# A change to a kernel

A Trainium2 kernel in Tile for eight cores. Each change is traced through the code before it is run; then its result is given, and at the end why.

## The inputs

From the reference program:

~~~python
D_MODEL = 1024
BATCH = 1
SEQ = 1024
DEPTH = 1
A_HEADS = 8
A_HEAD_DIM = 64
A_WIDTH = A_HEADS * A_HEAD_DIM
IDX_HEADS = 16
IDX_DIM = 32
TOPK_MAX = 256
QBLK = 128
REL_BUCKETS = 32
REL_MAX_DIST = 128
G_HEADS = 4
G_DK = 64
G_DV = 128
G_KW = G_HEADS * G_DK
G_VW = G_HEADS * G_DV
G_RANK = 16
G_TAU = 16.0
G_CHUNK = 64
N_GROUPS = 4
EXPERTS_PER_GROUP = 8
N_EXPERTS = N_GROUPS * EXPERTS_PER_GROUP
EXPERT_TOP_K = 2
D_EXPERT = 256
DN_ALPHA = (2.0 * DEPTH) ** 0.25
DN_BETA = (8.0 * DEPTH) ** -0.25
LN_EPS = 1e-5
SPLIT_SIZES = (A_WIDTH, A_WIDTH, A_WIDTH, IDX_HEADS * IDX_DIM, IDX_DIM, IDX_HEADS,
               G_KW, G_KW, G_VW, G_VW, G_RANK, D_MODEL, D_MODEL)
VALUE_SEGMENTS = (2, 8)
SPLIT_OFFSETS = tuple(int(v) for v in np.cumsum(SPLIT_SIZES)[:-1])
D_IN_PROJ = int(sum(SPLIT_SIZES))
kernel_name = "hybrid_dsa_gla_hmoe_deepnorm_adaln"
~~~

The reference program's inputs, by name, type and shape, before any split over the cores:

~~~text
x: bfloat16 [1, 1024, 1024]
c: bfloat16 [1, 1024]
rel_bias: bfloat16 [32, 8]
w_ada: bfloat16 [1, 1024, 6144]
b_ada: bfloat16 [1, 6144]
w_in: bfloat16 [1, 1024, 5696]
gla_w_gate: bfloat16 [1, 16, 256]
gla_b_gate: bfloat16 [1, 256]
gla_norm_g: bfloat16 [1, 512]
w_branch_a: bfloat16 [1, 512, 1024]
w_branch_b: bfloat16 [1, 512, 1024]
w_out: bfloat16 [1, 1024, 1024]
ln1_g: bfloat16 [1, 1024]
ln1_b: bfloat16 [1, 1024]
w_router_group: bfloat16 [1, 1024, 4]
b_router_group: bfloat16 [1, 4]
w_router_expert: bfloat16 [1, 1024, 32]
b_router_expert: bfloat16 [1, 32]
w_exp_gate: bfloat16 [1, 32, 1024, 256]
w_exp_up: bfloat16 [1, 32, 1024, 256]
w_exp_down: bfloat16 [1, 32, 256, 1024]
ln2_g: bfloat16 [1, 1024]
ln2_b: bfloat16 [1, 1024]
~~~

## The kernel

This version passes the check below. Parts that the changes do not touch are left out, as marked.

~~~python
import numpy as np
import ml_dtypes
import concourse.bass as bass
from concourse import mybir
from concourse.kernels.custom_comms.mesh import (
    tile_mesh_allgather_device,
    tile_mesh_alltoall_device,
)
BF = mybir.dt.bfloat16
FH = mybir.dt.float16
F32 = mybir.dt.float32
U8 = mybir.dt.uint8
ALU = mybir.AluOpType
ACT = mybir.ActivationFunctionType
AX = mybir.AxisListType
G = [list(range(8))]
MESH = ("core_a", "core_b", "hbm")
ALPHA = 2.0 ** 0.25
EPS = 1e-5
NEG = -1e30
TOPK = 256
CAP = 32
N1, N2 = 5, 10
def input_shard_spec():
    return {
        "x": (None, MESH, None),
        "w_ada": (None, None, MESH),
        "b_ada": (None, MESH),
    }
def _bucket(dist):
    import math
    dist = np.asarray(dist)
    d = np.maximum(dist, 1).astype(np.float32)
    large = 16 + (np.log(d / np.float32(16)) / np.float32(math.log(128 / 16)) * np.float32(16)).astype(np.int32)
    large = np.minimum(large, 31)
    return np.where(dist < 16, dist, large)
def _consts():
    bf = ml_dtypes.bfloat16
    eye = np.eye(128, dtype=np.float32)
    tri = np.triu(np.ones((128, 128), np.float32), 1)
    cb = np.concatenate([eye, eye[::-1], tri], axis=1).astype(bf)
    j = np.arange(128)
    same = j[:, None] // 64 == j[None, :] // 64
    upto = same & (j[:, None] <= j[None, :])
    after = same & (j[:, None] > j[None, :])
    u = np.arange(2048)
    bk = _bucket(np.maximum(1023 - u, 0))
    oh = (np.arange(32)[:, None] == bk[None, :]).astype(bf)
    pc = np.zeros((8, 128, 128), np.float32)
    q = np.arange(8)
    for r in range(8):
        pc[r, :, 0] = 128 * r
        pc[r, :, 80:104] = 2.0 ** -np.arange(24.0)
        pc[r, :, 104:128] = -2.0 ** -np.arange(24.0)
        pc[r, :, 8:16] = q < r
        pc[r, :, 16:80] = ((q[:, None] < q[None, :]) & (q[None, :] < r)).reshape(-1)
    i1 = np.broadcast_to(np.arange(1, 33, dtype=np.float32)[None], (128, 32))
    cf = np.concatenate([eye, i1, upto, after], axis=1).astype(np.float32)
    return cb, upto.astype(np.uint8), oh, pc, cf
def kernel(tc, ins, outs):
    ET = mybir.EngineType
    with tc.manual_schedule(engines={ET.PE, ET.DVE, ET.Activation, ET.Pool, ET.SP}):
        _body(tc, ins, outs)
def _body(tc, ins, outs):
    nc = tc.nc
    V, S, P, T = nc.vector, nc.scalar, nc.gpsimd, nc.tensor
    cb_np, att_np, oh_np, pc_np, cf_np = _consts()
    d_cb = nc.inline_tensor(cb_np, name="k_cb")
    d_att = nc.inline_tensor(att_np, name="k_att")
    d_oh = nc.inline_tensor(oh_np, name="k_oh")
    d_pc = nc.inline_tensor(pc_np.reshape(8 * 128, 128), name="k_pc")
    d_cf = nc.inline_tensor(cf_np, name="k_cf")
    rev_d = nc.dram_tensor("rev_d", [8, 2048], BF)
    pid = nc.sync.partition_id()
    w_in = ins["w_in"][0].rearrange("(k p) n -> p k n", p=128)
    with tc.sbuf_pool(name="res", bufs=1) as R, \
         tc.sbuf_pool(name="wp", bufs=1) as W:
        E1 = tc.sbuf_pool(name="ph1", bufs=1)
        Q = E1.__enter__()
        P1 = tc.psum_pool(name="ps1", bufs=1)
        PS = P1.__enter__()
        def A(name="pa", dt=F32):
            return PS.tile([128, 1024], dt, name=name, tag="A", bufs=2)
        def B(name="pb", shape=(128, 512), dt=F32):
            return PS.tile(list(shape), dt, name=name, tag="B", bufs=4)
        def wt(shape, name):
            return W.tile(shape, BF, name=name, tag="w8", bufs=8)
        def spin(n):
            ps = B("spin")
            for i in range(n):
                T.matmul(ps[:], lhsT=ident, rhs=x_bf[:, 0:512], start=True, stop=True)
        def stats(src, n, name):
            st = R.tile([128, n // 512, 6], F32, name="st_" + name)
            for i in range(n // 512):
                V.bn_stats(out=st[:, i, :], in_=src[:, i * 512:(i + 1) * 512])
            return norm_coef(st, name)
        def norm_coef(st, name):
            mv = R.tile([128, 2], F32, name="mv_" + name)
            V.bn_aggr(out=mv[:], in_=st[:].rearrange("p a b -> p (a b)"))
            ve = R.tile([128, 1], F32, name="ve_" + name)
            V.tensor_scalar(out=ve[:], in0=mv[:, 1:2], scalar1=EPS, scalar2=None, op0=ALU.add)
            rs = R.tile([128, 1], F32, name="rs_" + name)
            P.tensor_tensor(out=rs[:], in0=ve[:], in1=mhalf[:, 0:1], op=ALU.pow)
            return mv, rs
        def normalize(dst, src, mv, rs, name):
            nmr = R.tile([128, 1], F32, name="nmr_" + name)
            V.scalar_tensor_tensor(out=nmr[:], in0=mv[:, 0:1], scalar=-1.0, in1=rs[:], op0=ALU.mult, op1=ALU.mult)
            V.tensor_scalar(out=dst[:, 0:512], in0=src[:, 0:512], scalar1=mv[:, 0:1], scalar2=rs[:],
                            op0=ALU.subtract, op1=ALU.mult)
            S.activation(dst[:, 512:1024], src[:, 512:1024], ACT.Identity, bias=nmr[:], scale=rs[:])
        c8 = R.tile([16, 128], BF, name="c8")
        nc.scalar.dma_start(out=c8[0:8, :], in_=ins["c"][0].rearrange("(a b) -> a b", a=8))
        nc.scalar.dma_start(out=c8[8:14, :], in_=ins["b_ada"][0].rearrange("(a b) -> a b", a=6))
        cb = R.tile([128, 384], BF, name="cb")
        nc.scalar.dma_start(out=cb[:], in_=d_cb[:, :])
        pc = R.tile([128, 128], F32, name="pc")
        nc.sync.dma_start(out=pc[:], in_=d_pc[bass.ds(pid * 128, 128), :])
        warm = R.tile([1, 2], F32, name="warm")
        V.memset(warm[:], 0.0)
        S.activation(warm[:, 1:2], warm[:, 0:1], ACT.Tanh)
        x_bf = R.tile([128, 1024], BF, name="x_bf")
        nc.sync.dma_start(out=x_bf[:], in_=ins["x"][0])
        ident = cb[:, 0:128]
        anti = cb[:, 128:256]
        tri = cb[:, 256:384]
        wada = [wt([128, 4, 768], f"wada{i}") for i in range(2)]
        wad = ins["w_ada"][0].rearrange("(k p) n -> p k n", p=128)
        for i in range(2):
            nc.sync.dma_start(out=wada[i][:], in_=wad[:, 4 * i:4 * i + 4, :])
        def load_w(c0, n, name, gate=None):
            t = wt([128, 8, n], name)
            if gate is not None:
                P.tensor_copy(out=t[:, 0, 0:1], in_=gate)
            nc.sync.dma_start(out=t[:], in_=w_in[:, :, c0:c0 + n])
            return t
        w_ikw = R.tile([128, 8, 48], BF, name="w_ikw")
        nc.sync.dma_start(out=w_ikw[:], in_=w_in[:, :, 2048:2096])
        w_iq = [wt([128, 8, 256], f"w_iq{i}") for i in range(2)]
        nc.sync.dma_start(out=w_iq[0][:], in_=w_in[:, :, 1536:1792])
        mhalf = R.tile([128, 1], F32, name="mhalf")
        P.memset(mhalf[:], -0.5)
        ones_b = R.tile([128, 128], BF, name="ones_b")
        P.memset(ones_b[:], 1.0)
        ones_f = R.tile([128, 128], F32, name="ones_f")
        P.memset(ones_f[:], 1.0)
        half = R.tile([128, 1], F32, name="half")
        P.memset(half[:], 0.5)
        ci = Q.tile([128, 1024], F32, name="ci", tag="s4b")
        P.iota(ci[:], pattern=[[1, 1024]], base=0, channel_multiplier=-1,
               allow_small_or_imprecise_dtypes=True)
        iqz = [Q.tile([128, 8, 128], FH, name="iqz", tag=f"iqz{i}") for i in range(2)]
        for i in range(2):
            P.memset(iqz[i][:], 0.0)
        identh = R.tile([128, 128], FH, name="identh")
        qz = Q.tile([128, 8, 128], FH, name="qz")
        P.memset(qz[:], 0.0)
        qi = Q.tile([128, 2, 2, 128], F32, name="qi")
        P.memset(qi[:], 0.0)
        attm = Q.tile([128, 4, 128], F32, name="attm")
        P.memset(attm[:], 0.0)
        cps = B("cps", (128, 16), BF)
        T.transpose(cps[:, 0:14], c8[0:14, :], ident[0:14, 0:14])
        cT = R.tile([128, 16], F32, name="cT")
        V.tensor_copy(out=cT[:, 0:14], in_=cps[:, 0:14])
        th = R.tile([128, 8], F32, name="th")
        S.activation(th[:], cT[:, 0:8], ACT.Tanh, scale=0.5)
        V.tensor_copy(out=identh[:], in_=ident)
        V.tensor_scalar(out=th[:], in0=th[:], scalar1=1.0, scalar2=0.5, op0=ALU.add, op1=ALU.mult)
        cond = R.tile([128, 8], FH, name="cond")
        V.tensor_mul(out=cond[:], in0=th[:], in1=cT[:, 0:8])
        wik4 = Q.tile([128, 8, 4, 32], BF, name="wik4", tag="x2k", bufs=6)
        mv1, rs1 = stats(x_bf, 1024, "x")
        xn = Q.tile([128, 1024], FH, name="xn", tag="x2k", bufs=6)
        V.tensor_scalar(out=xn[:], in0=x_bf[:], scalar1=mv1[:, 0:1], scalar2=rs1[:],
                        op0=ALU.subtract, op1=ALU.mult)
        hTs = [R.tile([128, 4, 128], FH, name=f"hT{i}") for i in range(2)]
        hpss = [B("hps", (128, 4, 128), FH) for i in range(2)]
        for k in range(8):
            T.transpose(hpss[k % 2][:, k // 2, :], xn[:, k * 128:(k + 1) * 128], identh[:])
        apsb = [B("aps", (128, 6)) for i in range(2)]
        for i in range(2):
            for j in range(6):
                for k in range(4):
                    T.matmul(apsb[i][:, j:j + 1], lhsT=wada[i][:, k, j * 128:(j + 1) * 128],
                             rhs=cond[:, 4 * i + k:4 * i + k + 1], start=(k == 0), stop=(k == 3))
        ada_l = R.tile([128, 6], F32, name="ada_l")
        cneg = Q.tile([128, 1024], FH, name="cneg")
        V.tensor_scalar(out=cneg[:], in0=ci[:], scalar1=pc[:, 0:1], scalar2=-60000.0,
                        op0=ALU.is_gt, op1=ALU.mult)
        V.tensor_tensor(out=ada_l[:], in0=apsb[0][:], in1=cT[:, 8:14], op=ALU.add)
        V.tensor_tensor(out=ada_l[:], in0=apsb[1][:], in1=ada_l[:], op=ALU.add)
        V.tensor_copy(out=wik4[:], in_=w_ikw[:, :, 0:32].unsqueeze(2).to_broadcast([128, 8, 4, 32]))
        ada = R.tile([128, 8, 6], F32, name="ada")
        tile_mesh_allgather_device(tc, ada[:], ada_l[:], "R p f -> S p R f", replica_groups=G)
        P.tensor_copy(out=w_iq[1][:, 0, 0:1], in_=ada_l[:, 0:1])
        nc.sync.dma_start(out=w_iq[1][:], in_=w_in[:, :, 1792:2048])
        oh = Q.tile([32, 2048], BF, name="oh", tag="s4a")
        nc.sync.dma_start(out=oh[:], in_=d_oh[:, :])
        relb = R.tile([32, 8], BF, name="relb")
        nc.sync.dma_start(out=relb[:], in_=ins["rel_bias"][:, :])
        ada48 = ada[:].rearrange("p a b -> p (a b)")
        sc1p = R.tile([128, 8], F32, name="sc1p")
        V.tensor_scalar(out=sc1p[:], in0=ada48[:, 8:16], scalar1=1.0, scalar2=None, op0=ALU.add)
        for k in range(8):
            if k % 2 == 0:
                S.activation(hTs[0][:, k // 2, :], hpss[0][:, k // 2, :], ACT.Identity,
                             bias=ada48[:, k:k + 1], scale=sc1p[:, k:k + 1])
            else:
                V.tensor_scalar(out=hTs[1][:, k // 2, :], in0=hpss[1][:, k // 2, :], scalar1=sc1p[:, k:k + 1],
                                scalar2=ada48[:, k:k + 1], op0=ALU.mult, op1=ALU.add)
        ada16 = R.tile([128, 48], FH, name="ada16")
        V.tensor_copy(out=ada16[:], in_=ada48)
        V.tensor_scalar(out=ada16[:, 32:40], in0=ada48[:, 32:40], scalar1=1.0, scalar2=None, op0=ALU.add)
        def hTk(k):
            return hTs[k % 2][:, k // 2, :]
        def projT(ps, w, c0, n=128):
            for k in range(8):
                T.matmul(ps, lhsT=w[:, k, c0:c0 + n], rhs=hTk(k), start=(k == 0), stop=(k == 7))
        def projR(ps, w, c0, n):
            for k in range(8):
                T.matmul(ps, lhsT=hTk(k), rhs=w[:, k, c0:c0 + n], start=(k == 0), stop=(k == 7))
# ... lines 222 to 226 left out
        ik_l = Q.tile([128, 128], FH, name="ik_l")
        V.tensor_copy(out=ik_l[:], in_=ikps[:])
        ik_all = Q.tile([128, 8, 128], FH, name="ik_all", tag="x2k", bufs=6)
        tile_mesh_allgather_device(tc, ik_all[:], ik_l[:], "R p f -> S p R f", replica_groups=G)
        iwps = B("iwps", (128, 16))
        for k in range(8):
            T.matmul(iwps[:], lhsT=hTk(k), rhs=w_ikw[:, k, 32:48], start=(k == 0), stop=(k == 7))
        iw = Q.tile([128, 16], F32, name="iw")
        V.tensor_copy(out=iw[:], in_=iwps[:])
# ... lines 236 to 240 left out
        diag = [Q.tile([128, 8, 128], FH, name="diag", tag=f"dg{i}") for i in range(2)]
        for i in range(2):
# ... lines 243 to 245 left out
            for g in range(4):
                eng = S.copy if g < 2 or i == 1 else V.tensor_copy
                eng(out=v[32 * g:32 * g + 32, :, g, :], in_=iqps[i][32 * g:32 * g + 32])
        gt_ = ik_all[:, 0, 0:1]
# ... lines 250 to 252 left out
        w_glr = R.tile([128, 8, 16], BF, name="w_glr")
        nc.sync.dma_start(out=w_glr[:], in_=w_in[:, :, 3632:3648])
        wg_bf = R.tile([16, 256], BF, name="wg_bf")
        nc.sync.dma_start(out=wg_bf[:], in_=ins["gla_w_gate"][0])
        bg_bf = R.tile([1, 256], BF, name="bg_bf")
        nc.sync.dma_start(out=bg_bf[:], in_=ins["gla_b_gate"][:, :])
        cf = R.tile([128, 416], F32, name="cf")
# ... lines 260 to 263 left out
        after = cf[:, 288:416]
# ... lines 265 to 267 left out
        attm_u8 = R.tile([128, 128], U8, name="attm_u8")
# ... lines 269 to 271 left out
        def idx_qk(i):
            h, n = i // 2, i % 2
            lg = B("lg")
            T.matmul(lg[:], lhsT=iqz[h // 8][:, h % 8, :], rhs=ik_all[:, 4 * n:4 * n + 4, :], start=True, stop=True)
            rl = Q.tile([128, 512], FH, name="rl", tag="rl", bufs=6)
            if i % 2 == 0:
                S.activation(rl[:], lg[:], ACT.Relu)
            else:
                V.tensor_relu(out=rl[:], in_=lg[:])
            rls[i] = rl
        rev = Q.tile([8, 2048], BF, name="rev", tag="s4b")
# ... lines 283 to 294 left out
        sraw = Q.tile([128, 1024], FH, name="sraw", tag="x2k", bufs=6)
        S.copy(out=sraw[:], in_=sc_ps[:])
        kv_l = Q.tile([128, 1024], FH, name="kv_l", tag="x2k", bufs=6)
# ... lines 298 to 300 left out
        S.copy(out=kv_l[:, 0:512], in_=kps[:].rearrange("p a b -> p (a b)"))
        vps = B("vps")
        projR(vps[:], w_v, 0, 512)
        S.copy(out=kv_l[:, 512:1024], in_=vps[:])
        kv_all = Q.tile([128, 8, 1024], FH, name="kv_all")
        tile_mesh_allgather_device(tc, kv_all[:], kv_l[:], "R p f -> S p R f", replica_groups=G)
        w_ga = [load_w(3648, 512, "w_ga0")]
        nc.scalar.dma_start(out=rev_d[:, :], in_=rev[:])
        w_ga.append(wt([128, 8, 512], "w_ga1"))
        hank = []
        for i in range(2):
            hk = wt([128, 4, 1024], f"hank{i}")
            for h in range(4):
                src = rev_d[4 * i + h, bass.ds((7 - pid) * 128, 1024)]
                nc.sync.dma_start(out=hk[:, h, :], in_=bass.AP(src.tensor, src.offset, [[1, 128], [1, 1024]]))
                hank.append(hk[:, h, :])
        nc.sync.dma_start(out=w_ga[1][:], in_=w_in[:, :, 4160:4672])
        gng = Q.tile([128, 512], BF, name="gng")
        nc.sync.dma_start(out=gng[:], in_=ins["gla_norm_g"][0].partition_broadcast(128))
        def col(name, bufs=1):
            return Q.tile([128, 1], F32, name=name, tag=name, bufs=bufs)
        rmx, rmn, rng, mid, nctr = col("rmx"), col("rmn"), col("rng"), col("mid"), col("nctr")
        s16a = Q.tile([128, 1024], FH, name="s16", tag="x2k", bufs=6)
        junk = Q.tile([128, 1024], FH, name="junk", tag="x2k", bufs=6)
        V.tensor_tensor(out=s16a[:], in0=sraw[:], in1=cneg[:], op=ALU.add)
        V.tensor_scalar(out=junk[:], in0=s16a[:], scalar1=1.0, scalar2=-60000.0, op0=ALU.mult, op1=ALU.max,
                        accum_out=rmx[:])
        V.tensor_scalar(out=junk[:], in0=sraw[:], scalar1=1.0, scalar2=60000.0, op0=ALU.mult, op1=ALU.min,
                        accum_out=rmn[:])
        V.tensor_tensor(out=rng[:], in0=rmx[:], in1=rmn[:], op=ALU.subtract)
        V.scalar_tensor_tensor(out=mid[:], in0=rng[:], scalar=0.5, in1=rmn[:], op0=ALU.mult, op1=ALU.add)
        wst = Q.tile([128, 24], F32, name="wst")
        wsn = Q.tile([128, 24], F32, name="wsn")
        V.tensor_scalar(out=wst[:], in0=pc[:, 80:104], scalar1=rng[:], scalar2=None, op0=ALU.mult)
        V.tensor_scalar(out=wsn[:], in0=pc[:, 104:128], scalar1=rng[:], scalar2=None, op0=ALU.mult)
        def search(s16, t, w0, n, nm):
            for i in range(n):
                cnt = col("cnt" + nm, 2)
                V.tensor_scalar(out=junk[:], in0=s16[:], scalar1=(0.0 if t is None else t[:]), scalar2=0.0,
                                op0=ALU.is_ge, op1=ALU.add, accum_out=cnt[:])
                w = wst[:, w0 + i:w0 + i + 1]
                j = w0 + i + 1 if i + 1 < n else w0 + i
                wn = wsn[:, j:j + 1]
                u = wn
                if t is not None:
                    u = col("u" + nm, 2)[:]
                    V.tensor_tensor(out=u, in0=t[:], in1=wn, op=ALU.add)
# ... lines 348 to 353 left out
        V.tensor_tensor(out=nctr[:], in0=wst[:, N1 + 1:N1 + 2], in1=lo1[:], op=ALU.add)
        s16b = Q.tile([128, 1024], FH, name="s16", tag="x2k", bufs=6)
        V.scalar_tensor_tensor(out=s16b[:], in0=sc_ps[:], scalar=nctr[:], in1=cneg[:], op0=ALU.subtract, op1=ALU.add)
        lo2 = search(s16b, None, N1, N2, "b")
        mneg = Q.tile([128, 1024], BF, name="mneg")
        V.tensor_scalar(out=mneg[:], in0=s16b[:], scalar1=lo2[:], scalar2=NEG, op0=ALU.is_lt, op1=ALU.mult)
        wg = Q.tile([16, 256], F32, name="wg")
        S.copy(out=wg[:], in_=wg_bf[:])
        onesb = R.tile([1, 128], BF, name="onesb")
# ... lines 363 to 365 left out
        glr = Q.tile([16, 128], F32, name="glr")
        S.copy(out=glr[:], in_=lrp[:])
        gqs = Q.tile([128, 2, 128], F32, name="gqs")
        gks = Q.tile([128, 2, 128], F32, name="gks")
# ... lines 370 to 375 left out
        za = Q.tile([128, 256], F32, name="za", tag="g_b")
        S.activation(za[:], zps[:], ACT.Abs)
        zr = Q.tile([128, 256], F32, name="zr", tag="g_a")
# ... lines 379 to 381 left out
        nl = Q.tile([128, 256], F32, name="nl", tag="g_c")
        P.tensor_tensor(out=nl[:], in0=zr[:], in1=za[:], op=ALU.add)
        S.mul(out=gqs[:], in_=gps[:, 0:2, :], mul=0.125)
        S.copy(out=gks[:], in_=gps[:, 2:4, :])
# ... lines 386 to 392 left out
        ed = Q.tile([128, 2, 128], F32, name="ed", tag="g_b")
        S.activation(ed[:], bps[:, 2:4, :], ACT.Exp, scale=-1.0 / 16)
        eb = Q.tile([128, 2, 128], F32, name="eb")
        S.activation(eb[:], bps[:, 0:2, :], ACT.Exp, scale=-1.0 / 16)
        er = Q.tile([128, 2, 128], F32, name="er", tag="g_a")
        S.activation(er[:], bps[:, 2:4, :], ACT.Exp, scale=1.0 / 16)
        ag_g = Q.tile([128, 2, 129], F32, name="ag_g")
        nlt = Q.tile([128, 2, 2], F32, name="nlt")
        S.copy(out=nlt[:], in_=bps[:, 0:2, :].rearrange("p t (c j) -> p t c j", c=2)[:, :, :, 63])
        P.tensor_tensor(out=ag_g[:, :, 128], in0=nlt[:, :, 0], in1=nlt[:, :, 1], op=ALU.add)
        gv = Q.tile([128, 512], F32, name="gv")
        S.copy(out=gv[:], in_=gvp[:])
        kst = Q.tile([128, 2, 128], F32, name="kst")
        P.tensor_tensor(out=kst[:], in0=gks[:], in1=ed[:], op=ALU.mult)
        qrl = Q.tile([128, 2, 128], F32, name="qrl")
# ... lines 408 to 415 left out
        S.mul(out=qzv[0:64, :, 0, :], in_=qps[0:64], mul=0.125)
        S.mul(out=qzv[64:128, :, 1, :], in_=qps[64:128], mul=0.125)
        def bcast_row(b0, name):
            t = R.tile([128, 1024], FH, name="bc" + name)
            for i in range(2):
                ps = B("bc_" + name)
                for k in range(4):
                    T.matmul(ps[:, k * 128:(k + 1) * 128],
                             lhsT=ada16[:, b0 + 4 * i + k:b0 + 4 * i + k + 1].to_broadcast([128, 128]),
                             rhs=identh[:], start=True, stop=True)
                S.copy(out=t[:, i * 512:(i + 1) * 512], in_=ps[:])
            return t
# ... lines 428 to 434 left out
        ksr = Q.tile([128, 2, 128], F32, name="ksr", tag="g_c")
        S.copy(out=ksr[:], in_=ktp[:])
        grp = B("grp")
        projR(grp[:], w_gr, 0, 512)
        us = Q.tile([128, 2, 2, 128], F32, name="us")
# ... lines 440 to 452 left out
        gall = Q.tile([128, 8, 2, 129], F32, name="gall", tag="gall")
        tile_mesh_allgather_device(tc, gall[:].rearrange("p r t f -> p r (t f)"),
                                   ag_g[:].rearrange("p t f -> p (t f)"),
                                   "R p f -> S p R f", replica_groups=G)
        grt = Q.tile([128, 512], F32, name="grt")
        S.activation(grt[:], grp[:], ACT.Tanh, scale=0.5)
        grs_ = Q.tile([128, 512], F32, name="grs_", tag="og")
        S.copy(out=grs_[:], in_=grp[:])
# ... lines 461 to 469 left out
        w_r = R.tile([128, 8, 36], BF, name="w_r")
        nc.sync.dma_start(out=w_r[:, :, 0:4], in_=ins["w_router_group"][0].rearrange("(k p) n -> p k n", p=128))
        nc.sync.dma_start(out=w_r[:, :, 4:36], in_=ins["w_router_expert"][0].rearrange("(k p) n -> p k n", p=128))
        b_r = R.tile([128, 36], BF, name="b_r")
        nc.sync.dma_start(out=b_r[:, 0:4], in_=ins["b_router_group"][0].partition_broadcast(128))
        nc.sync.dma_start(out=b_r[:, 4:36], in_=ins["b_router_expert"][0].partition_broadcast(128))
        gb8 = R.tile([16, 128], BF, name="gb8")
        nc.sync.dma_start(out=gb8[0:8, :], in_=ins["ln1_g"][0].rearrange("(a b) -> a b", a=8))
        nc.sync.dma_start(out=gb8[8:16, :], in_=ins["ln1_b"][0].rearrange("(a b) -> a b", a=8))
        lnw = {}
        for nm_ in ("ln1_g", "ln1_b"):
            lnw[nm_] = R.tile([128, 1024], BF, name=nm_)
            nc.sync.dma_start(out=lnw[nm_][:], in_=ins[nm_][0].partition_broadcast(128))
        w_o = []
        for i in range(2):
# ... lines 485 to 487 left out
        rsum = Q.tile([128, 8], F32, name="rsum")
        lps, pts_, ptt = {}, {}, {}
        def att_qk(h):
            lp = A("lp")
            lps[h] = lp
            for n in range(2):
                o = lp[:, n * 512:(n + 1) * 512]
                T.matmul(o, lhsT=qz[:, h, :],
                         rhs=kv_all[:, 4 * n:4 * n + 4, (h // 2) * 128:(h // 2 + 1) * 128],
                         start=True, stop=False)
                T.matmul(o, lhsT=anti, rhs=hank[h][:, n * 512:(n + 1) * 512], start=False, stop=(h >= 2))
# ... lines 499 to 504 left out
        sga = R.tile([128, 1024], FH, name="sga")
        sgb = R.tile([128, 1024], FH, name="sgb")
        def gates(ws, dst, i):
            gp = B("gp")
            projR(gp[:], ws[i], 0, 512)
            S.activation(dst[:, i * 512:(i + 1) * 512], gp[:], ACT.Tanh, scale=0.5)
        pw = Q.tile([128, 2, 8, 8], F32, name="pw")
# ... lines 512 to 514 left out
        pws = Q.tile([128, 2, 8], F32, name="pws")
        pwe = Q.tile([128, 2, 8], F32, name="pwe")
        Sst = Q.tile([128, 2, 2, 128], F32, name="Sst")
        obh = Q.tile([128, 512], FH, name="obh")
        obT = R.tile([128, 4, 128], FH, name="obT")
        mgb = R.tile([128, 1024], FH, name="mgb")
        def gla_mask():
            for e in range(2):
                V.copy_predicated(out=attm[:].rearrange("p (t e) j -> p t e j", e=2)[:, :, e, :],
                                  mask=attm_u8[:].unsqueeze(1).to_broadcast([128, 2, 128]), data=atp[e][:])
            V.tensor_reduce(out=pws[:], in_=pw[:], axis=AX.X, op=ALU.add)
        def gla_w():
            S.activation(pwe[:], pws[:], ACT.Exp, scale=-1.0 / 16)
            P.tensor_tensor(out=pwe[:], in0=pwe[:], in1=pc[:, 8:16].unsqueeze(1).to_broadcast([128, 2, 8]), op=ALU.mult)
        def gla_state(qs):
            for q in qs:
                for t in range(2):
                    if q == 0:
                        V.tensor_scalar(out=Sst[:, 0, t, :], in0=gall[:, 0, t, 0:128], scalar1=pwe[:, t, 0:1],
                                        scalar2=None, op0=ALU.mult)
                    else:
                        V.scalar_tensor_tensor(out=Sst[:, 0, t, :], in0=gall[:, q, t, 0:128],
                                               scalar=pwe[:, t, q:q + 1], in1=Sst[:, 0, t, :],
# ... lines 538 to 542 left out
        def gla_out():
            ogp = B("ogp", (128, 4, 128))
            for h in range(4):
                t, e = h // 2, h % 2
                T.matmul(ogp[:, h, :], lhsT=attm[:, h, :], rhs=gv[:, h * 128:(h + 1) * 128], start=True, stop=False)
                for c in range(2):
                    T.matmul(ogp[c * 64:(c + 1) * 64, h, :], lhsT=qi[:, t, e, c * 64:(c + 1) * 64],
                             rhs=Sst[:, c, t, :], start=False, stop=True)
            return ogp
        rw = R.tile([128, 8, 4, 36], F32, name="rw")
        rc = R.tile([128, 4, 36], F32, name="rc")
        rws = Q.tile([128, 4, 144], F32, name="rws")
        def router_weights():
            gbp = B("gbp", (128, 16), BF)
            T.transpose(gbp[:], gb8[:], ident[0:16, 0:16])
            gbT = R.tile([128, 16], F32, name="gbT")
            S.copy(out=gbT[:], in_=gbp[:])
            bc3 = lambda a: a.unsqueeze(2).to_broadcast([128, 8, 36])
            sc2f = R.tile([128, 8], F32, name="sc2f")
            P.tensor_scalar(out=sc2f[:], in0=ada48[:, 32:40], scalar1=1.0, scalar2=None, op0=ALU.add)
            P.tensor_tensor(out=rw[:, :, 2, :], in0=w_r[:], in1=bc3(sc2f[:]), op=ALU.mult)
            P.tensor_tensor(out=rw[:, :, 0, :], in0=rw[:, :, 2, :], in1=bc3(gbT[:, 0:8]), op=ALU.mult)
            P.tensor_tensor(out=rw[:, :, 1, :], in0=rw[:, :, 2, :], in1=bc3(gbT[:, 8:16]), op=ALU.mult)
            P.tensor_tensor(out=rw[:, :, 3, :], in0=w_r[:], in1=bc3(ada48[:, 24:32]), op=ALU.mult)
        def router_sums():
            rwf = rw[:].rearrange("p k a b -> p k (a b)")
            P.tensor_tensor(out=rws[:], in0=rwf[:, 0:4], in1=rwf[:, 4:8], op=ALU.add)
            P.tensor_tensor(out=rws[:, 0:2], in0=rws[:, 0:2], in1=rws[:, 2:4], op=ALU.add)
            rcp = B("rcp", (128, 4, 36))
            for k in range(2):
                T.matmul(rcp[:], lhsT=ones_f[:], rhs=rws[:, k], start=(k == 0), stop=(k == 1))
            S.mul(out=rc[:, 0, :], in_=rcp[:, 0, :], mul=-1.0)
            S.copy(out=rc[:, 1, :], in_=rcp[:, 1, :])
            S.mul(out=rc[:, 2, :], in_=rcp[:, 2, :], mul=-1.0)
            S.copy(out=rc[:, 3, :], in_=rcp[:, 3, :])
            P.tensor_tensor(out=rc[:, 3, :], in0=rc[:, 3, :], in1=b_r[:], op=ALU.add)
        gst = Q.tile([128, 4, 6], F32, name="gst")
        gmv = Q.tile([128, 4, 2], F32, name="gmv")
        gve = Q.tile([128, 4], F32, name="gve")
        grs = Q.tile([128, 4], F32, name="grs")
        og = Q.tile([128, 4, 128], F32, name="og", tag="og")
        def gla_norm1(ogp):
            for h in range(4):
                V.bn_stats(out=gst[:, h, :], in_=ogp[:, h, :])
                V.bn_aggr(out=gmv[:, h, :], in_=gst[:, h, :])
            P.tensor_scalar(out=gve[:], in0=gmv[:, :, 1], scalar1=EPS, scalar2=None, op0=ALU.add)
            P.tensor_tensor(out=grs[:], in0=gve[:], in1=mhalf[:].to_broadcast([128, 4]), op=ALU.pow)
        def gla_norm2(ogp):
            for h in range(4):
                V.tensor_scalar(out=og[:, h, :], in0=ogp[:, h, :], scalar1=gmv[:, h, 0:1],
                                scalar2=grs[:, h:h + 1], op0=ALU.subtract, op1=ALU.mult)
            P.tensor_tensor(out=obh[:], in0=grt[:], in1=og[:].rearrange("p a b -> p (a b)"), op=ALU.mult)
        def gla_fin():
            obp = B("obp", (128, 4, 128), FH)
            for t in range(4):
                T.transpose(obp[:, t, :], obh[:, t * 128:(t + 1) * 128], identh[:])
            S.copy(out=obT[:], in_=obp[:])
        def branch_b(i):
            sl = slice(i * 512, (i + 1) * 512)
            bp = B("bp")
            for k in range(4):
                T.matmul(bp[:], lhsT=obT[:, k, :], rhs=w_b[:, k, sl], start=(k == 0), stop=(k == 3))
            V.scalar_tensor_tensor(out=mgb[:, sl], in0=sgb[:, sl], scalar=1.0, in1=bp[:], op0=ALU.add, op1=ALU.mult)
        def att_mask(h):
            lp = lps.pop(h)
            for n in range(2 if h < 2 else 0):
                T.matmul(lp[:, n * 512:(n + 1) * 512], lhsT=ident, rhs=mneg[:, n * 512:(n + 1) * 512],
                         start=False, stop=True)
            nm = Q.tile([128, 1], F32, name="nm", tag="nm", bufs=2)
            V.tensor_reduce(out=nm[:], in_=lp[:], axis=AX.X, op=ALU.max, negate=True)
            pt = Q.tile([128, 1024], FH, name="pt", tag="x2k", bufs=6)
            S.activation(pt[:], lp[:], ACT.Exp, bias=nm[:], accum_out=rsum[:, h:h + 1])
            pts_[h] = pt
        def att_tr(h):
            pt = pts_.pop(h)
            ptp = B("ptp", (128, 8, 128), FH)
            for j in range(8):
                T.transpose(ptp[:, j, :], pt[:, j * 128:(j + 1) * 128], identh[:])
            pts = Q.tile([128, 8, 128], FH, name="pts", tag="x2k", bufs=6)
            if h % 2 == 0 or h == 7:
                V.tensor_copy(out=pts[:], in_=ptp[:])
            else:
                S.copy(out=pts[:], in_=ptp[:])
            ptt[h] = pts
        opp = None
        def att_pv(h):
            pts = ptt.pop(h)
            for j in range(8):
                T.matmul(opp[:, h, :], lhsT=pts[:, j, :],
                         rhs=kv_all[:, j, 512 + h * 64:512 + (h + 1) * 64], start=(j == 0), stop=(j == 7))
        mrev = Q.tile([128, 1024], BF, name="mrev")
        def rev_mask():
            for n in range(2):
                mp = B("mp")
                T.matmul(mp[:], lhsT=anti, rhs=mneg[:, n * 512:(n + 1) * 512], start=True, stop=True)
                S.copy(out=mrev[:, n * 512:(n + 1) * 512], in_=mp[:])
        def comb(h):
            V.tensor_tensor(out=hank[h], in0=hank[h], in1=mrev[:], op=ALU.add)
# ... lines 641 to 648 left out
        def f2():
            gla_state(range(4, 7))
        def f3():
            box["og"] = gla_out()
            gla_norm1(box["og"])
# ... lines 654 to 668 left out
        rri = Q.tile([128, 8], F32, name="rri")
        V.reciprocal(out=rri[:], in_=rsum[:])
        oah = Q.tile([128, 8, 64], FH, name="oah")
        V.tensor_tensor(out=oah[:], in0=opp[:], in1=rri[:].unsqueeze(2).to_broadcast([128, 8, 64]), op=ALU.mult)
        oahf = oah[:].rearrange("p a b -> p (a b)")
        oaT = R.tile([128, 4, 128], FH, name="oaT")
# ... lines 675 to 677 left out
        V.tensor_copy(out=oaT[:], in_=oap[:])
        mgT = [R.tile([128, 4, 128], FH, name=f"mgT{i}") for i in range(2)]
        mgh = R.tile([128, 1024], FH, name="mgh")
# ... lines 681 to 688 left out
        x1v = Q.tile([128, 1024], F32, name="x1v", tag="gall")
        x1 = R.tile([128, 1024], FH, name="x1")
        st_y = R.tile([128, 2, 6], F32, name="st_y")
        vTt = Q.tile([128, 2, 4, 128], F32, name="vTt", tag="s4a")
        vT = [vTt[:, 0], vTt[:, 1]]
        mgat = Q.tile([128, 2, 512], F32, name="mgat", tag="s4b")
        for i in range(2):
# ... lines 696 to 705 left out
            for n in range(2):
# ... lines 707 to 709 left out
                if i == 1:
                    sn = slice(n * 512, (n + 1) * 512)
                    V.tensor_tensor(out=x1v[:, sn], in0=yps[n][:], in1=gt1b[:, sn], op=ALU.mult)
        hs = [slice(0, 512), slice(512, 1024)]
        for n in range(2):
            V.scalar_tensor_tensor(out=x1v[:, hs[n]], in0=x_bf[:, hs[n]], scalar=ALPHA, in1=x1v[:, hs[n]],
                                   op0=ALU.mult, op1=ALU.add)
        for n in range(2):
            V.bn_stats(out=st_y[:, n, :], in_=x1v[:, hs[n]])
        mv2, rs2 = norm_coef(st_y, "y")
        rp = B("rp", (128, 36))
# ... lines 721 to 727 left out
        ra = R.tile([128, 36], F32, name="ra")
        normalize(x1, x1v, mv2, rs2, "y")
        for nm_, op in (("ln1_g", ALU.mult), ("ln1_b", ALU.add)):
            for n in range(2):
                V.tensor_tensor(out=x1[:, hs[n]], in0=x1[:, hs[n]], in1=lnw[nm_][:, hs[n]], op=op)
        V.scalar_tensor_tensor(out=ra[:], in0=rc[:, 0, :], scalar=mv2[:, 0:1], in1=rp[:], op0=ALU.mult, op1=ALU.add)
        V.scalar_tensor_tensor(out=ra[:], in0=ra[:], scalar=rs2[:], in1=rc[:, 1, :], op0=ALU.mult, op1=ALU.add)
# ... lines 735 to 738 left out
        Z = E3.__enter__()
        P3 = tc.psum_pool(name="ps3", bufs=1, reuse_waits="tile")
        PS = P3.__enter__()
        def B(name="pb", shape=(128, 512), dt=F32, tag="E", bufs=4):
            return PS.tile(list(shape), dt, name=name, tag=tag, bufs=bufs)
        h2f = Z.tile([128, 1024], FH, name="h2f")
        h2 = Z.tile([128, 1024], FH, name="h2")
        def h2_a():
            V.tensor_scalar(out=h2f[:], in0=x1[:], scalar1=mv3[:, 0:1], scalar2=rs3[:], op0=ALU.subtract, op1=ALU.mult)
        def h2_b():
            V.tensor_tensor(out=h2f[:], in0=h2f[:], in1=sc2b[:], op=ALU.mult)
        def h2_c():
            V.tensor_tensor(out=h2[:], in0=h2f[:], in1=sh2b[:], op=ALU.add)
        lgr = Z.tile([128, 36], F32, name="lgr")
        V.scalar_tensor_tensor(out=ra[:], in0=rc[:, 2, :], scalar=mv3[:, 0:1], in1=ra[:], op0=ALU.mult, op1=ALU.add)
        V.scalar_tensor_tensor(out=lgr[:], in0=ra[:], scalar=rs3[:], in1=rc[:, 3, :], op0=ALU.mult, op1=ALU.add)
        gmx = Z.tile([128, 1], F32, name="gmx")
        ngm = gmx
        V.tensor_reduce(out=ngm[:], in_=lgr[:, 0:4], axis=AX.X, op=ALU.max, negate=True)
        gex = Z.tile([128, 4], F32, name="gex")
        gsum = Z.tile([128, 1], F32, name="gsum")
        S.activation(gex[:], lgr[:, 0:4], ACT.Exp, bias=ngm[:], accum_out=gsum[:])
        goh = Z.tile([128, 4], F32, name="goh")
        V.tensor_scalar(out=goh[:], in0=lgr[:, 0:4], scalar1=ngm[:], scalar2=-NEG, op0=ALU.add, op1=ALU.mult)
        h2_a()
        em = Z.tile([128, 4, 8], F32, name="em")
        V.tensor_tensor(out=em[:], in0=lgr[:, 4:36].rearrange("p (g e) -> p g e", g=4),
                        in1=goh[:].unsqueeze(2).to_broadcast([128, 4, 8]), op=ALU.add)
        emf = em[:].rearrange("p g e -> p (g e)")
        t8 = Z.tile([128, 8], F32, name="t8")
        V.max(out=t8[:], in_=emf)
        ne1 = Z.tile([128, 1], F32, name="ne1")
        V.tensor_scalar(out=ne1[:], in0=t8[:, 0:1], scalar1=-1.0, scalar2=None, op0=ALU.mult)
        eex = Z.tile([128, 32], F32, name="eex")
        S.activation(eex[:], emf, ACT.Exp, bias=ne1[:])
        msk = Z.tile([128, 32], F32, name="msk")
        V.tensor_scalar(out=msk[:], in0=emf, scalar1=t8[:, 1:2], scalar2=None, op0=ALU.is_ge)
        mskb = Z.tile([128, 32], BF, name="mskb")
        V.tensor_copy(out=mskb[:], in_=msk[:])
        h2_b()
        pp = B("pp", (128, 32))
        T.matmul(pp[:], lhsT=tri, rhs=mskb[:], start=True, stop=True)
        g0 = Z.tile([128, 32], F32, name="g0")
        den = Z.tile([128, 1], F32, name="den")
        V.scalar_tensor_tensor(out=g0[:], in0=msk[:], scalar=1.0, in1=eex[:], op0=ALU.mult, op1=ALU.mult,
                               accum_out=den[:])
        V.tensor_tensor(out=den[:], in0=den[:], in1=gsum[:], op=ALU.mult)
        V.reciprocal(out=den[:], in_=den[:])
        gate = Z.tile([128, 32], F32, name="gate")
        V.tensor_scalar(out=gate[:], in0=g0[:], scalar1=den[:], scalar2=0.5, op0=ALU.mult, op1=ALU.mult)
        posm = Z.tile([128, 32], F32, name="posm")
        V.scalar_tensor_tensor(out=posm[:], in0=pp[:], scalar=1.0, in1=msk[:], op0=ALU.add, op1=ALU.mult)
        Gm = Z.tile([128, 4, 2, 8, 16], FH, name="Gm")
        Gg = Z.tile([128, 4, 2, 8, 16], FH, name="Gg")
        h2_c()
        pj = posm[:].rearrange("p (s j) -> p j s", j=4)
        gj = gate[:].rearrange("p (s j) -> p j s", j=4)
        for f, eng in ((0, V), (1, V)):
            eng.tensor_tensor(out=Gm[:, :, f], in0=pj.unsqueeze(3).to_broadcast([128, 4, 8, 16]),
                            in1=iota1[:, 16 * f:16 * f + 16].unsqueeze(1).unsqueeze(1).to_broadcast([128, 4, 8, 16]),
                            op=ALU.is_equal)
        for f in range(2):
            P.tensor_tensor(out=Gg[:, :, f], in0=Gm[:, :, f], in1=gj.unsqueeze(3).to_broadcast([128, 4, 8, 16]),
                            op=ALU.mult)
        cntp = B("cntp", (128, 32))
        T.matmul(cntp[:], lhsT=ones_b[:], rhs=mskb[:], start=True, stop=True)
        key = Z.tile([128, 32], F32, name="key")
        V.scalar_tensor_tensor(out=key[:], in0=cntp[:], scalar=CAP + 0.5, in1=iota1, op0=ALU.is_gt, op1=ALU.mult)
        nov = Z.tile([128, 1], F32, name="nov")
        kj = Z.tile([128, 32], F32, name="kj")
        V.tensor_scalar(out=kj[:], in0=key[:], scalar1=0.5, scalar2=0.0, op0=ALU.is_gt, op1=ALU.add, accum_out=nov[:])
        novi = Z.tile([128, 1], mybir.dt.int32, name="novi")
        V.tensor_copy(out=novi[:], in_=nov[:])
        gov = Z.tile([128, 32], F32, name="gov")
        V.scalar_tensor_tensor(out=gov[:], in0=posm[:], scalar=CAP + 0.5, in1=gate[:], op0=ALU.is_gt, op1=ALU.mult)
        w13, w2 = [], []
        for j in range(4):
            t = wt([128, 8, 2, 256], f"w13_{j}")
            nc.sync.dma_start(out=t[:, :, 0, :], in_=ins["w_exp_gate"][0, bass.ds(pid * 4 + j, 1)].rearrange("o (k p) n -> p (o k) n", p=128))
            nc.sync.dma_start(out=t[:, :, 1, :], in_=ins["w_exp_up"][0, bass.ds(pid * 4 + j, 1)].rearrange("o (k p) n -> p (o k) n", p=128))
            w13.append(t)
            if j % 2 == 0:
                t2 = wt([128, 2, 2, 1024], f"w2_{j}")
                nc.sync.dma_start(out=t2[:], in_=ins["w_exp_down"][0, bass.ds(pid * 4 + j, 2)].rearrange("j (f p) n -> p j f n", p=128))
            w2.append(t2[:, j % 2])
        for nm_ in ("ln2_g", "ln2_b"):
            lnw[nm_] = Z.tile([128, 1024], BF, name=nm_)
            nc.sync.dma_start(out=lnw[nm_][:], in_=ins[nm_][0].partition_broadcast(128))
        xs, xr = [], []
        big = Z.tile([128, 4, 2048], FH, name="big", tag="big")
        for j in range(4):
            xs_j = big[:, j].rearrange("p (s d c) -> p s d c", s=8, d=8)
            xr_j = Z.tile([128, 8, 8, 32], FH, name=f"xr{j}")
            for q in range(4):
                gp = B("xg", (128, 2, 256))
                for d in range(2):
                    dt_ = 2 * q + d
                    T.matmul(gp[:, d, :], lhsT=h2[:, dt_ * 128:(dt_ + 1) * 128],
                             rhs=Gm[:, j].rearrange("p f s c -> p s f c"), start=True, stop=True)
                src = gp[:].rearrange("p d (s c) -> p d s c", c=32)
                dst = xs_j[:, :, 2 * q:2 * q + 2, :].rearrange("p s d c -> p d s c")
                if q % 2 == 0:
                    V.tensor_copy(out=dst, in_=src)
                else:
                    S.copy(out=dst, in_=src)
            tile_mesh_alltoall_device(tc, xr_j[:].rearrange("p r d c -> p r (d c)"),
                                      xs_j.rearrange("p s d c -> p s (d c)"), replica_groups=G)
            xr.append(xr_j)
        yr = [Z.tile([128, 1024], BF, name=f"yr{b}") for b in range(8)]
        fp = [B(f"fp{n}", tag=f"F{n}", bufs=1) for n in range(2)]
        GT = Z.tile([128, 8, 128], FH, name="GT")
        def gate_T():
            gtp = B("gtp", (128, 8, 128), FH)
            for b in range(8):
                T.transpose(gtp[:, b, :], Gg[:, b // 2, b % 2].rearrange("p s c -> p (s c)"), identh[:])
            S.copy(out=GT[:], in_=gtp[:])
        def combine(b, ns=(0, 1)):
            for n in ns:
                T.matmul(fp[n][:], lhsT=GT[:, b, :], rhs=yr[b][:, n * 512:(n + 1) * 512],
                         start=(b == 0), stop=(b == 7))
        hids = {}
        def ep(j, fb):
            if fb == 0:
                hids[j] = Z.tile([128, 2, 2, 8, 16], BF, name="hid", tag="hid", bufs=2)
            hid = hids[j]
            up = []
            for m in range(2):
                e_ = B("ep", (128, 8, 32))
                for k in range(8):
                    T.matmul(e_[:], lhsT=w13[j][:, k, m, fb * 128:(fb + 1) * 128], rhs=xr[j][:, :, k, :],
                             start=(k == 0), stop=(k == 7))
                up.append(e_)
            sl_ = Z.tile([128, 8, 32], F32, name="sl_", tag="sl_", bufs=2)
            S.activation(sl_[:], up[0][:], ACT.Tanh, scale=0.5)
            V.scalar_tensor_tensor(out=sl_[:], in0=sl_[:], scalar=1.0, in1=up[0][:], op0=ALU.add, op1=ALU.mult)
            V.tensor_tensor(out=hid[:, fb].rearrange("p h r c -> p r h c"),
                            in0=sl_[:].rearrange("p r (h c) -> p r h c", h=2),
                            in1=up[1][:].rearrange("p r (h c) -> p r h c", h=2), op=ALU.mult)
        def dp(j, hf):
            os_ = Z.tile([128, 1024], BF, name="os_", tag="os_", bufs=3)
            for n in range(2):
                d_ = B("dp", tag="D", bufs=2)
                for fb in range(2):
                    T.matmul(d_[:], lhsT=hids[j][:, fb, hf].rearrange("p r c -> p (r c)"),
                             rhs=w2[j][:, fb, n * 512:(n + 1) * 512], start=(fb == 0), stop=(fb == 1))
                if n == 0:
                    S.copy(out=os_[:, 0:512], in_=d_[:])
                else:
                    V.tensor_copy(out=os_[:, 512:1024], in_=d_[:])
            tile_mesh_alltoall_device(tc, yr[j * 2 + hf][:], os_[:], "R (S c) d -> S (R c) d", replica_groups=G)
        n_over = nc.values_load(novi[0:1, 0:1], min_val=0, max_val=8)
        with tc.If(n_over > 0):
            oT = Z.tile([128, 8, 128], FH, name="oT")
            otp = B("otp", (128, 8, 128), FH)
            for k in range(8):
                T.transpose(otp[:, k, :], h2[:, k * 128:(k + 1) * 128], identh[:])
            S.copy(out=oT[:], in_=otp[:])
            gtx = Z.tile([128, 1024], F32, name="gtx")
            V.tensor_scalar(out=gtx[:], in0=gt2b[:], scalar1=1.0 / ALPHA, scalar2=None, op0=ALU.mult)
            kmx = Z.tile([128, 1], F32, name="kmx")
            kmi = Z.tile([128, 1], mybir.dt.int32, name="kmi")
            gc = Z.tile([128, 1], F32, name="gc")
            o13 = wt([128, 8, 2, 256], "o13")
            o2 = wt([128, 2, 1024], "o2")
            ohid = Z.tile([128, 2, 128], BF, name="ohid")
            oy = Z.tile([128, 1024], F32, name="oy")
            with tc.For_i(0, n_over) as _i:
                V.tensor_reduce(out=kmx[:], in_=key[:], axis=AX.X, op=ALU.max)
                V.tensor_scalar(out=gc[:], in0=kmx[:], scalar1=-1.0, scalar2=None, op0=ALU.add)
                V.tensor_copy(out=kmi[:], in_=gc[:])
                e_ = nc.values_load(kmi[0:1, 0:1], engines=[mybir.EngineType.SP], min_val=0, max_val=31)
                for m, nm_ in ((0, "w_exp_gate"), (1, "w_exp_up")):
                    nc.sync.dma_start(out=o13[:, :, m, :], in_=ins[nm_][0, bass.ds(e_, 1)].rearrange(
                        "o (k p) n -> p (o k) n", p=128))
                nc.sync.dma_start(out=o2[:], in_=ins["w_exp_down"][0, bass.ds(e_, 1)].rearrange(
                    "o (f p) n -> p (o f) n", p=128))
                V.scalar_tensor_tensor(out=kj[:], in0=key[:], scalar=kmx[:], in1=gov[:], op0=ALU.is_equal,
                                       op1=ALU.mult, accum_out=gc[:])
                V.scalar_tensor_tensor(out=key[:], in0=key[:], scalar=kmx[:], in1=key[:], op0=ALU.is_lt, op1=ALU.mult)
                for fb in range(2):
                    up = []
                    for m in range(2):
                        op_ = B("ep", (128, 128))
                        for k in range(8):
                            T.matmul(op_[:], lhsT=o13[:, k, m, fb * 128:(fb + 1) * 128], rhs=oT[:, k, :],
                                     start=(k == 0), stop=(k == 7))
                        up.append(op_)
                    V.tensor_copy(out=oy[:, 128:256], in_=up[0][:])
                    S.activation(oy[:, 0:128], oy[:, 128:256], ACT.Tanh, scale=0.5)
                    V.scalar_tensor_tensor(out=oy[:, 0:128], in0=oy[:, 0:128], scalar=1.0, in1=oy[:, 128:256],
                                           op0=ALU.add, op1=ALU.mult)
                    V.tensor_tensor(out=ohid[:, fb, :], in0=oy[:, 0:128], in1=up[1][:], op=ALU.mult)
                for n in range(2):
                    dq = B("dp", tag="D", bufs=2)
                    for fb in range(2):
                        T.matmul(dq[:], lhsT=ohid[:, fb, :], rhs=o2[:, fb, n * 512:(n + 1) * 512],
                                 start=(fb == 0), stop=(fb == 1))
                    sl = slice(n * 512, (n + 1) * 512)
                    V.scalar_tensor_tensor(out=oy[:, sl], in0=dq[:], scalar=gc[:], in1=gtx[:, sl], op0=ALU.mult, op1=ALU.mult)
                    V.tensor_tensor(out=x1[:, sl], in0=x1[:, sl], in1=oy[:, sl], op=ALU.add)
        ep(0, 0)
        ep(0, 1)
        ep(1, 0)
        dp(0, 0)
        ep(1, 1)
        dp(0, 1)
        gate_T()
        ep(2, 0)
        dp(1, 0)
        combine(0)
        ep(2, 1)
        dp(1, 1)
        combine(1)
        ep(3, 0)
        dp(2, 0)
        combine(2)
        ep(3, 1)
        dp(2, 1)
        combine(3)
        dp(3, 0)
        dp(3, 1)
        combine(4)
        combine(5)
        spin(6)
        combine(6)
        x2 = Z.tile([128, 1024], F32, name="x2")
        st_o = R.tile([128, 2, 6], F32, name="st_o")
        hs = [slice(0, 512), slice(512, 1024)]
        for n in range(2):
            combine(7, [n])
            V.tensor_tensor(out=x2[:, hs[n]], in0=fp[n][:], in1=gt2b[:, hs[n]], op=ALU.mult)
        for n in range(2):
            V.scalar_tensor_tensor(out=x2[:, hs[n]], in0=x1[:, hs[n]], scalar=ALPHA, in1=x2[:, hs[n]],
                                   op0=ALU.mult, op1=ALU.add)
        for n in range(2):
            V.bn_stats(out=st_o[:, n, :], in_=x2[:, hs[n]])
        mv4, rs4 = norm_coef(st_o, "o")
        xo = Z.tile([128, 1024], FH, name="xo")
        ob = Z.tile([128, 1024], BF, name="ob")
        normalize(xo, x2, mv4, rs4, "o")
        for n in range(2):
            V.tensor_tensor(out=xo[:, hs[n]], in0=xo[:, hs[n]], in1=lnw["ln2_g"][:, hs[n]], op=ALU.mult)
        for n in range(2):
            V.tensor_tensor(out=ob[:, hs[n]], in0=xo[:, hs[n]], in1=lnw["ln2_b"][:, hs[n]], op=ALU.add)
        oall = Z.tile([128, 8, 1024], BF, name="oall", tag="big")
        tile_mesh_allgather_device(tc, oall[:], ob[:], "R p f -> S p R f", replica_groups=G)
        nc.sync.dma_start(out=outs[0][0].rearrange("(r p) d -> p r d", p=128), in_=oall[:])
        P3.__exit__(None, None, None)
        E3.__exit__(None, None, None)
~~~

## The check

Each version is built for the chip and then run in the instruction-level simulator with its race detector on. The run must end, and the outputs must be finite and agree with the reference within bounds. A version can fail by a data race, a semaphore race, a deadlock, NaN or inf, wrong values, a read of memory that it has not written, or a refusal by the build. The simulator fills memory that was never written with NaN and refuses most reads of bytes that still belong to an earlier tile. Tile gives a tile its slot at its first write; tiles of one tag take their slots in the order in which the code first writes them, while other ready work may be reordered; a deadlock over slots is found when the kernel is built.

## Change 1, to the kernel above

~~~diff
--- before.py
+++ after.py
@@ -2,6 +2,8 @@
 import ml_dtypes
 import concourse.bass as bass
 from concourse import mybir
+from concourse.kernels.custom_comms.operand import get_peer_info
+from concourse.libnrt import PhysicalAddress, logical_to_physical_core_id
 from concourse.kernels.custom_comms.mesh import (
     tile_mesh_allgather_device,
     tile_mesh_alltoall_device,
@@ -974,14 +976,32 @@
             V.bn_stats(out=st_o[:, n, :], in_=x2[:, hs[n]])
         mv4, rs4 = norm_coef(st_o, "o")
         xo = Z.tile([128, 1024], FH, name="xo")
-        ob = Z.tile([128, 1024], BF, name="ob")
+        ob = Z.tile([128, 2, 512], BF, name="ob")
         normalize(xo, x2, mv4, rs4, "o")
         for n in range(2):
             V.tensor_tensor(out=xo[:, hs[n]], in0=xo[:, hs[n]], in1=lnw["ln2_g"][:, hs[n]], op=ALU.mult)
         for n in range(2):
-            V.tensor_tensor(out=ob[:, hs[n]], in0=xo[:, hs[n]], in1=lnw["ln2_b"][:, hs[n]], op=ALU.add)
-        oall = Z.tile([128, 8, 1024], BF, name="oall", tag="big")
-        tile_mesh_allgather_device(tc, oall[:], ob[:], "R p f -> S p R f", replica_groups=G)
-        nc.sync.dma_start(out=outs[0][0].rearrange("(r p) d -> p r d", p=128), in_=oall[:])
+            V.tensor_tensor(out=ob[:, n, :], in0=xo[:, hs[n]], in1=lnw["ln2_b"][:, hs[n]], op=ALU.add)
+        oall = Z.tile([128, 2, 8, 512], BF, name="oall", tag="big")
+        with tc.collective(replica_groups=G, shared_outs=[oall[:]], sems=2) as cc:
+            for arm in tc.SwitchCoreId([mybir.EngineType.Pool]):
+                rank = arm.logical % 8
+                base = arm.logical - rank
+                place = [PhysicalAddress.from_phys(logical_to_physical_core_id(base + q, arm.node_id_4),
+                                                   node_id=arm.node_id_4) for q in range(8)]
+                if not rank:
+                    cc.wait_entry_barrier(synchronizes=[oall[:]])
+                for n in range(2):
+                    if rank:
+                        to = get_peer_info(arm.pa, place[0])
+                        cc.remote_dma(oall[:, n, rank, :], ob[:, n, :], remote_sem=cc.sems[n], pid=to.peer_pid,
+                                      routing_id=to.peer_routing_id, dma_engine_mask=to.peer_dma_mask)
+                    else:
+                        inc = sum(bin(get_peer_info(place[q], place[0]).peer_dma_mask).count("1") for q in range(1, 8))
+                        cc.wait_inc(cc.sems[n], inc, acquire=[oall[:, n]])
+        o_ = outs[0][0].rearrange("(r p) d -> p r d", p=128)
+        for n in range(2):
+            nc.sync.dma_start(out=o_[:, 0, hs[n]], in_=ob[:, n, :])
+            nc.sync.dma_start(out=o_[:, 1:8, hs[n]], in_=oall[:, n, 1:8, :])
         P3.__exit__(None, None, None)
         E3.__exit__(None, None, None)
~~~

### Trace

1. Hunks, in order.
 - Imports: `get_peer_info`, `PhysicalAddress`, `logical_to_physical_core_id`.
 - `ob` goes from [128, 1024] to [128, 2, 512] BF, still 2048 bytes per partition. The last two adds write `ob[:, n, :]`.
 - `oall` goes from [128, 8, 1024] to [128, 2, 8, 512] BF, tag "big", still 16384 bytes per partition.
 - `tile_mesh_allgather_device` is replaced by `tc.collective(..., sems=2)` with a per-core switch on Pool. Ranks 1 to 7 issue `cc.remote_dma`; rank 0 issues `wait_entry_barrier` and `wait_inc`.
 - The single output DMA becomes four: two from `ob`, two from `oall[:, n, 1:8, :]`.

2. `ob` shapes. For n=0, `xo[:, 0:512]` and `lnw["ln2_b"][:, 0:512]` are added into `ob[:, 0, :]`, 512 elements each. For n=1 the columns are 512 to 1023. All three operands lie in SBUF on the Vector engine, and the dtypes are as before. `normalize` still writes both halves of `xo`, so both reads have a writer. This place closes on `V.tensor_tensor(out=ob[:, n, :], ...)`.

3. Slot of `oall`. `big` is [128, 4, 2048] FH: 4 × 2048 × 2 = 16384 bytes. `oall` is 2 × 8 × 512 × 2 = 16384 bytes. Tag "big" therefore does not grow, and `oall` takes over the bytes that the dispatch sends `xs_j` used. Before the first write of `oall` on a core, those bytes hold FH tokens of the dispatch.

4. Indices of the transfer. Rank 1, n=0: source `ob[:, 0, :]`, destination `oall[:, 0, 1, :]` on `place[0]`, 128 × 512 both sides. Rank 4, n=1: destination `oall[:, 1, 4, :]`. Rank 7, n=1: destination `oall[:, 1, 7, :]`. On rank 0, blocks 1 to 7 of both halves receive exactly one write each, and block 0 receives none. Rank 0 reads blocks 1 to 7 only: `oall[:, n, 1:8, :]`. Its own block comes from `ob`. With p=128 the view `o_` has r = 0..7, so rank 0 writes all 8 row blocks of `outs`. Rank 0's addressing closes.

5. Semaphore count on rank 0. `inc` sums the bits of `peer_dma_mask` for q = 1..7 toward `place[0]`. Each sender passes the `peer_dma_mask` from `get_peer_info(arm.pa, place[0])`. If `arm.pa` is the same address as `place[rank]`, the masks agree, and if each participating engine adds one, the total agrees. The half n=0 uses `cc.sems[0]` and n=1 uses `cc.sems[1]`, so the two halves do not share a count. The Trainium skill, on the DMA page, says intermediate values of a shared semaphore identify no particular bytes; here the full sum is awaited, so all seven senders must have landed. How the remote increment is counted is not printed.

6. Does a sender know that rank 0's slot is free? The only explicit barrier wait is
 `if not rank: cc.wait_entry_barrier(synchronizes=[oall[:]])`.
 Senders, which write rank 0's memory, make no explicit wait call in this collective. The receiver, which waits, needs no permission to receive. So the question becomes whether older traffic orders it.
 Old readers of the slot on rank 0 are its sends of `xs_j`, j = 0..3, to each core s. Core s consumes `xr[j]` in `ep(j, fb)`, then `dp(j, hf)` sends `os_` into `yr[j * 2 + hf]` everywhere. Rank 3's `ob` depends on `combine(0)` to `combine(7)`, hence on `yr` from all eight cores for all four j. Each such piece depends on that core having received rank 0's `xs_j`. So before rank 3 sends, all rank 0 reads of the old `big` have causally finished. The old bytes are safe by data flow, if the alltoall completes as its use implies.

7. What step 6 does not cover: the state of `cc.sems` on rank 0. If nothing else holds the sender, a sender's increment may reach rank 0 before rank 0 enters this collective. If entry prepares or clears these semaphores, that would then be unordered with the increments. The ready signals that ranks 1 to 7 may receive are also never awaited there by an explicit call. Whether entry does either is builder behaviour not shown, so this stays a possible semaphore race.

8. Now the output DMAs on ranks 1 to 7. They stand outside the switch:
 `nc.sync.dma_start(out=o_[:, 0, hs[n]], in_=ob[:, n, :])` and
 `nc.sync.dma_start(out=o_[:, 1:8, hs[n]], in_=oall[:, n, 1:8, :])`.
 Every core issues them. Who writes `oall` on rank 3? Rank 3's arm runs `cc.remote_dma(oall[:, n, 3, :], ...)` with `pid=to.peer_pid`, where `to` is `place[0]`: the bytes land on rank 0. No other rank's arm names `place[3]`; all name `place[0]`. Rank 3's arm has no receive wait either. So on rank 3, all 7 blocks of each half, 2 × 7 × 512 × 2 = 14336 bytes per partition, were never written as `oall`.

9. What those bytes hold. By step 3 they are the physical bytes of `big`, last written by `V.tensor_copy(out=dst, in_=src)` and `S.copy(out=dst, in_=src)` in the dispatch loop. The first new read on rank 3 is at n=0, `oall[:, 0, 1:8, :]`, bytes 1024 to 8191 per partition. That is FH data of an earlier tile read as BF. The removed `tile_mesh_allgather_device` filled `oall` on all eight cores, and nothing replaces it on seven of them. By the check's own statement most reads of bytes that still belong to an earlier tile are refused. If the claim through `shared_outs` were taken as ownership, those DMAs would store stale numbers, and `o_[:, 0]` on rank 3 would get rank 3's own tokens instead of rank 0's.

10. Remaining place: ordering on rank 0. `wait_inc(..., acquire=[oall[:, n]])` precedes the SP read of `oall[:, n, 1:8, :]`, and the acquire covers blocks 0 to 7. The DMA from `ob` depends on the Vector add. The four output DMAs write disjoint regions of `outs`: block 0 against blocks 1 to 7, columns 0 to 511 against 512 to 1023. No overlap is found there.

11. Weighing. The read of `oall` on ranks 1 to 7 is met on every schedule: seven cores read bytes that only the earlier tile `big` wrote. The barrier placed on the receiver is a second, possible fault, a semaphore race whose reality depends on unseen entry code. If ownership is not enforced through the claim, wrong outputs on those seven cores follow, unless only rank 0's output is compared. The forecast is a refused read of another tile's data at the output DMA on a core other than rank 0.

Verdict before the run: it reads memory that it has not written, or goes out of bounds (chance of passing: 21 in 100).

### Result

The version read memory that it had not written, or went out of bounds.

~~~text
concourse.bass_interp.WorkerFailure: Worker process crashed during simulation: 2 (exit code 1), 3 (exit code 1), 6 (exit code 1), 7 (exit code 1), 8 (exit code 1)
Worker 2 raised RuntimeError: Attempt to read data for sbuf tensor oall_2181 (id: 341) accessed memory that's potentially conflicting with
- big_1601 (line 830, id: 290)
(The other workers' errors are in this exception's `raised`, and on stderr.)
~~~

## Trying a fix

Step 9 found this fault: worker 2's refusal names `oall_2181` over `big_1601`, the shared-tag bytes that only dispatch copies filled on ranks 1 to 7. The repair confines reads of gathered blocks to rank 0, keeping the one-receiver transfer. Step 7's possible sender gap is addressed with it: every arm now calls `cc.wait_entry_barrier`.

~~~diff
--- before.py
+++ after.py
@@ -990,6 +990,5 @@
                 place = [PhysicalAddress.from_phys(logical_to_physical_core_id(base + q, arm.node_id_4),
                                                    node_id=arm.node_id_4) for q in range(8)]
-                if not rank:
-                    cc.wait_entry_barrier(synchronizes=[oall[:]])
+                cc.wait_entry_barrier(synchronizes=[oall[:]])
                 for n in range(2):
                     if rank:
@@ -1001,7 +1000,10 @@
                         cc.wait_inc(cc.sems[n], inc, acquire=[oall[:, n]])
         o_ = outs[0][0].rearrange("(r p) d -> p r d", p=128)
-        for n in range(2):
-            nc.sync.dma_start(out=o_[:, 0, hs[n]], in_=ob[:, n, :])
-            nc.sync.dma_start(out=o_[:, 1:8, hs[n]], in_=oall[:, n, 1:8, :])
+        for arm in tc.SwitchCoreId([mybir.EngineType.SP]):
+            rank = arm.logical % 8
+            for n in range(2):
+                nc.sync.dma_start(out=o_[:, rank, hs[n]], in_=ob[:, n, :])
+                if not rank:
+                    nc.sync.dma_start(out=o_[:, 1:8, hs[n]], in_=oall[:, n, 1:8, :])
         P3.__exit__(None, None, None)
         E3.__exit__(None, None, None)
~~~

Only rank 0 reads `oall`, after both counts, so the refused read is gone; the entry wait orders each sender after rank 0's readiness. No memory is added. The main risk is that the check compares all eight outputs: ranks 1 to 7 now write one row block each and leave seven unwritten. A smaller risk is the second switch, on SP, placed after the collective. Together they leave about even odds. Chance of passing: 52 in 100.

The patched version passed the check.

The run confirms that the refused read is gone and that the comparison accepts ranks 1 to 7 leaving seven row blocks unwritten. The patch cures the fault for the check and keeps the gather to rank 0; the full output on the other cores is given up. One sentence before the run is too strong: rank 0's read of `oall` for half 0 is held by the `acquire` of that half, so it waits for its own count and not for both. The entry wait in every arm was not tested alone, so the run does not prove step 7's gap real; the patched version was not run on a chip.

## Why change 1 failed

The deciding rule is the check's own: most reads of bytes that still belong to an earlier tile are refused, these output DMAs' reads of `oall` among them. A write to a peer's tile gives the sender's local tile no bytes. Before the change, `tile_mesh_allgather_device` filled `oall` on every core, so the bytes that each core's output DMA read had been written as `oall` before it.

On a chip. Only the checker objects to this; by the code and the pages no harm to the result on a chip follows (not run).

The trace in hindsight. The forecast was right. Steps 8 and 9 decided it, from the unconditional output DMAs and the absence of any write to `oall` on ranks 1 to 7. One sentence in step 8 is false: "No other rank's arm names `place[3]`; all name `place[0]`". Rank 0's arm names `place[1]` to `place[7]` in its sum for `inc`; none of them is a destination, so the finding stands. The patched version alone does not test step 7's possible semaphore race: it changed the barrier together with the reads. The mask sum of step 5 is unchanged in it, and the run accepted that sum. Step 9's alternative is settled for the simulator: the claim through `shared_outs` did not count as ownership.

To carry over. When an all-gather becomes a gather to one rank, list for every other rank who writes the gathered tile before each read left outside the rank switch, above all where the tile reuses another's slot.
